# A change to a kernel

A Trainium2 kernel in raw Bass. Each change is traced through the code before it is run; then its result is given, and at the end why.

## The inputs

From the reference program:

~~~python
D_MODEL = 1024
BATCH = 1
SEQ = 256
DEPTH = 2
HEAD_DIM = 64
HEADS_PER_GROUP = 8
DILATION_GROUPS = ((128, 1), (512, 4), (2048, 16))
N_GROUPS = len(DILATION_GROUPS)
N_ATTN_HEADS = N_GROUPS * HEADS_PER_GROUP
QKV_WIDTH = N_ATTN_HEADS * HEAD_DIM
ATTN_OUT = HEADS_PER_GROUP * HEAD_DIM
CONV_WIDTH = D_MODEL
CONV_K = 3
D_FF = ((8 * D_MODEL // 3) + 127) // 128 * 128
IN_WIDTH = 3 * QKV_WIDTH + 3 * CONV_WIDTH + 2 * D_MODEL
NUM_BUCKETS = 32
MAX_DISTANCE = 2048
BLOCK = 128
N_SUB = 3
EPS = 1e-6
NEG_INF = -1e30
DEPTH_2 = 1
CHUNK = 64
N_HEADS = 16
N_KV_HEADS = 4
WINDOW = 128
WINDOW_CHUNKS = WINDOW // CHUNK
N_BUCKETS = 32
MAX_DISTANCE_2 = 128
LRU_WIDTH = D_MODEL
LRU_BLOCKS = 16
LRU_BLOCK = LRU_WIDTH // LRU_BLOCKS
CONV_WIDTH_2 = 4
LRU_C = 8.0
D_FF_2 = 2816
RMS_EPS = 1e-6
Q_W = N_HEADS * HEAD_DIM
KV_W = N_KV_HEADS * HEAD_DIM
IN_W = Q_W + 2 * KV_W + 2 * LRU_WIDTH
N_BRANCHES = 2
NEG_INF_2 = -1e30
_drawn_inputs = setup_inputs
def setup_inputs(seed=0):
    out = dict(first_inputs(seed))
    for name, value in second_inputs(seed + 1).items():
        if name != "x":
            out[name + "_2"] = value
    return out
def setup_inputs(seed=0):
    import zlib
    import numpy as np
    out = dict(_drawn_inputs(seed))
    spreads = {}
    factors = {'rg_a_b_2': 4.374, 'attn_sinks_2': 8.0, 'ffn2_post_g_2': 3.552}
    for name, (base, spread) in spreads.items():
        noise = np.random.default_rng([zlib.crc32(name.encode()), seed]).standard_normal(out[name].shape)
        drawn = base * np.exp(spread * noise) if base else spread * noise
        out[name] = __import__('jax').numpy.asarray(drawn.astype(out[name].dtype))
    for name, factor in factors.items():
        out[name] = (out[name] * factor).astype(out[name].dtype)
    return out
~~~

## The kernel

This version passes the check below. Parts that the changes do not touch are left out, as marked.

~~~python
import itertools
import math
from contextlib import ExitStack
import concourse.bass as bass
from concourse import mybir
F32 = mybir.dt.float32
F32R = mybir.dt.float32r
ALU = mybir.AluOpType
ACT = mybir.ActivationFunctionType
AX = mybir.AxisListType.X
P = 128
T = 256
D = 1024
KC = D // P
FF = 2816
UC = 256
NG = FF // UC
# ... lines 18 to 22 left out
ADA_UNITS = 3 * D // UC
STAGES = ("ffn", "mix1", "ffn", "ffn", "mix1", "ffn", "ffn", "mix2", "ffn")
UNITS = {"ffn": 3 * NG, "mix1": 48, "mix2": 34}
BASE = [sum(UNITS[k] for k in STAGES[:s]) for s in range(len(STAGES))]
# ... lines 27 to 51 left out
    k = n - BASE[s]
    if STAGES[s] != "ffn" or s == 6 or not LATE <= k <= LATE + 2:
        return n + 1
    return BASE[s] + (LATE + 3 if k == LATE else k)
def is_up(s, k):
    return STAGES[s] == "ffn" and k not in [down_unit(i) for i in range(NG)]
def slot_tables():
    slot, prev, full, last, free = [], [], [], {}, {}
    raws = [32, 32, 32]
    for s, kind in enumerate(STAGES):
        for k in range(UNITS[kind]):
            n = len(slot)
            if kind == "ffn" and k % 4 == 3 or kind != "ffn" and k == UNITS[kind] - 2:
                c = 3
            else:
                c = min(range(3), key=lambda q: free.get(q, -1))
            slot.append(c)
            prev.append(last.get(c, -1))
            last[c] = n
            free[c] = n + 3.5 if kind == "ffn" and k == LATE and s != 6 else n
            raws[n % 3] += 32 if is_up(s, k) else 16
            full.append(raws[n % 3])
# ... lines 74 to 81 left out
def ffn_ada(s):
# ... lines 83 to 86 left out
    units = [(p0, u) for u in range(u0, 12 if p1 > p0 else u1)] + [(p1, u) for u in range(u1 if p1 > p0 else 0)]
    units = iter(units)
    mid, end = [None] * NG, [None] * NG
    for i in range(1, NG):
        mid[i] = next(units)
        end[i] = next(units) if s == 0 and i in (4, 7) else None
    return mid, end
TWICE = [ada_no(*u) for u in ffn_ada(0)[1] if u]
def ada_full(n):
    return n + 3 - sum(k < n for k in TWICE)
MIX_ADA = (1, 3, 5, 6, 8, 10, 11, 13, 15)
TAIL_ADA = (0, 1, 3, 5, 7, 9, 11)
def mix_ada(s):
    return [(s, u) for u in range(8, 12)] + [(s + 1, u) for u in range(6)]
BARE = (5, 7)
def stat_events():
    ev = [("n", 0, t) for t in range(2)]
    for s in range(NORMS):
# ... lines 105 to 107 left out
            ev += [("n", s + 1, t) for t in range(2)] if s < 8 else []
        else:
            for t in range(2):
                ev += [("p", s, t)] if s == 6 else []
                ev += [("n", s + 1, t)]
    return {e: i for i, e in enumerate(ev)}
STAT = stat_events()
def by_act(Aq, t):
    return 4 if t == 0 and Aq <= 6 else 2
def evicted(Aq, t, j):
    tiles = [(q, u) for q in range(Aq) for u in range(2)] + [(Aq, u) for u in range(t)]
    if j < by_act(Aq, t):
        return "act", sum(by_act(*q) for q in tiles) + j + 1
    return "dve", sum(4 - by_act(*q) for q in tiles) + j - by_act(Aq, t) + 1
# ... lines 122 to 126 left out
def build(nc, a, out):
    ctx = ExitStack()
    with ctx:
        def sb(name, shape, dt=F32, where=None):
            return (where or ctx).enter_context(nc.sbuf_tensor(name, shape, dt))
        def sem(name):
            return ctx.enter_context(nc.semaphore(name))
        scr1 = nc.dram_tensor("bias_lines_1", (24, 384), F32, kind="Internal").ap()
        scr2 = nc.dram_tensor("bias_lines_2", (16, 384), F32, kind="Internal").ap()
        raw = sb("raw", [P, 4, 2048])
        hi = sb("hi", [P, 3, 2048], F32R)
        lo = sb("lo", [P, 3, 2048], F32R)
        x = sb("x", [P, 2, D])
        nh = sb("nh", [P, KC, T], F32R)
        nl = sb("nl", [P, KC, T], F32R)
        acc = sb("acc", [P, 3 * D])
        cH = sb("cH", [P, KC, T], F32R)
        cL = sb("cL", [P, KC, T], F32R)
        gate_b = sb("gate_b", [P, D])
        f1 = sb("f1", [P, 512])
        f2 = sb("f2", [P, 512])
        f3 = sb("f3", [P, 512])
# ... lines 149 to 159 left out
        rstd = sb("rstd", [P, len(STAT)])
# ... lines 161 to 167 left out
        with ExitStack() as r:
            S = sb("S", [P, 2, 768], F32, r)
# ... lines 170 to 172 left out
        with ExitStack() as r:
            w3 = sb("w3", [P, 2, 2048], F32R, r)
            ones_w = sb("ones_w", [P, P], F32, r)
            rowsq = sb("rowsq", [P, len(STAT), 4], F32, r)
# ... lines 177 to 179 left out
        with ExitStack() as r:
# ... lines 181 to 187 left out
        with ExitStack() as r:
# ... lines 189 to 191 left out
        with ExitStack() as r:
# ... lines 193 to 196 left out
        with ExitStack() as r:
            oH2 = sb("oH2", [P, KC, T], F32R, r)
            oL2 = sb("oL2", [P, KC, T], F32R, r)
            with ExitStack() as rr:
# ... lines 201 to 204 left out
            with ExitStack() as rr:
# ... lines 206 to 209 left out
        with ExitStack() as r:
            xn_a = sb("xn_a", [P, D], F32, r)
            ub_a = sb("ub_a", [P, KC, P], F32, r)
            ada_b = sb("ada_second", [P, 2 * D], F32, r)
            final_b = sb("final_b", [P, D], F32, r)
            sb("pad_b", [P, D], F32, r)
            xn_b = sb("xn_b", [P, D], F32, r)
# ... lines 217 to 221 left out
        def gate_home2(kind, j):
            return f2 if kind == "gc" else f3 if j % 2 else f1
# ... lines 224 to 226 left out
        wrg = raw[:, 3, :].rearrange("p (g c f) -> p g c f", g=2, c=KC)
# ... lines 228 to 237 left out
        hs = f3[:, :].rearrange("p (t f) -> p t f", t=2)
        sg = f1[:, :].rearrange("p (t f) -> p t f", t=2)
        PA = ctx.enter_context(nc.psum_tensor("PA", [P, 1024], F32))
        PB = ctx.enter_context(nc.psum_tensor("PB", [P, 1024], F32))
        PC = ctx.enter_context(nc.psum_tensor("PC", [P, 2048], F32))
        prod = [PA[:, 0:512], PA[:, 512:1024], PC[:, 1536:2048]]
        MOD = PB[:, 512:528]
        SC = PC[:, 0:1024]
        PT = PB[:, 0:768]
        OB = PC[:, 1024:1280]
        OT = PC[:, 1280:1536]
        RA = PB[:, 512:1024]
        RX = PC[:, 1536:2048]
        def pair(i):
            return PB if i % 2 else PA
        def turned(i):
            return pair(i)[:, :].rearrange("p (t x) -> p t x", t=2)[:, :, 0:UC].rearrange("p t (f q) -> p t f q", f=2)
        def by_tile(h):
            return h.rearrange("p f (t q) -> p t f q", t=2)
        raw_full = [sem(f"raw_full{i}") for i in range(4)]
        ada_full2 = sem("ada_full2")
        ada_d, ada_p, ada_used = sem("ada_d"), sem("ada_p"), sem("ada_used")
        first_low = sem("first_low")
        hi_done, lo_done, unit_done = sem("hi_done"), sem("lo_done"), sem("unit_done")
        gu0_done, d_done = sem("gu0_done"), sem("d_done")
        sil_done, h32_done, hT_done = sem("sil_done"), sem("h32_done"), sem("hT_done")
        hH_done, hL_done = sem("hH_done"), sem("hL_done")
        x_in, x_done, sq_done, std_done = sem("x_in"), sem("x_done"), sem("sq_done"), sem("std_done")
        xn_done, tn_done, ua_done, ud_done = sem("xn_done"), sem("tn_done"), sem("ua_done"), sem("ud_done")
        nh_done, nl_done = sem("nh_done"), sem("nl_done")
        rs_done = sem("rs_done")
        mod_done, mods_rdy = sem("mod_done"), sem("mods_rdy")
        gb_full, gate_mm, gate_rdy, fin_full = sem("gb_full"), sem("gate_mm"), sem("gate_rdy"), sem("fin_full")
        v_done = sem("v_done")
        b_full = [sem(f"b_full{i}") for i in range(2)]
        sc_done, lg_done, ex_done, t_done = sem("sc_done"), sem("lg_done"), sem("ex_done"), sem("t_done")
        pt_done, av_done, o_done = sem("pt_done"), sem("av_done"), sem("o_done")
        ot_done, oh_done, ol_done = sem("ot_done"), sem("oh_done"), sem("ol_done")
        cv_act, c32_done, cH_done = sem("cv_act"), sem("c32_done"), sem("cH_done")
        sg_done, m32_done = sem("sg_done"), sem("m32_done")
        mH_done, mL_done = sem("mH_done"), sem("mL_done")
        c_full, c_turned = sem("c_full"), sem("c_turned")
        in_full, rel_full, ones_rdy = sem("in_full"), sem("rel_full"), sem("ones_rdy")
        const_done, rowsT, vec_done, cs_done = sem("const_done"), sem("rowsT"), sem("vec_done"), sem("cs_done")
        lines_mm, lines_sb, lines_out = sem("lines_mm"), sem("lines_sb"), sem("lines_out")
        xc_done, rg_mm, gl_done = sem("xc_done"), sem("rg_mm"), sem("gl_done")
        lru_a, lru_v = sem("lru_a"), sem("lru_v")
        wrg_zero, wrg_full, sink_full = sem("wrg_zero"), sem("wrg_full"), sem("sink_full")
        b_rdy, kq_done, ks_done, cp_done = sem("b_rdy"), sem("kq_done"), sem("ks_done"), sem("cp_done")
        lam_a, lam_v = sem("lam_a"), sem("lam_v")
        out_full = sem("out_full")
        ada_v = a["ada_w"].rearrange("l (k p) f -> l p k f", p=P)
# ... lines 290 to 305 left out
        TAIL1 = [("ga", 0), ("ga", 1), ("ya", 0), ("gc", 0), ("yc", 0), ("gc", 1), ("yc", 1),
                 ("ga", 2), ("ga", 3), ("ya", 1), ("gc", 2), ("yc", 2), ("gc", 3), ("yc", 3)]
        TAIL2 = [(k, j) for j in range(4) for k in ("ga", "gc", "ya", "yc")]
        TAIL2 = TAIL2[:2] + TAIL2[4:5] + TAIL2[2:4] + TAIL2[5:]
        def tail_banks(tail, wide):
            n, out_ = 0, []
            for kind, j in tail:
                if kind == "ya" and wide:
                    out_.append(PC[:, 0:1024])
# ... lines 315 to 330 left out
        def d_ready(eng, s, t, h):
            if (t, h) == (1, 1):
                eng.wait_ge(unit_done, BASE[s] + UNITS[STAGES[s]])
            else:
                eng.wait_ge(d_done, 3 * s + 2 * t + h + 1)
        block = ctx.enter_context(nc.Block())
        @block.sync
        def _(sp):
            def load(n, *srcs):
                if n >= 3:
                    sp.wait_ge(lo_done, n - 2)
                elif n == 2:
                    sp.wait_ge(ada_p, 2)
                else:
                    sp.wait_ge(ada_d, 4 + n)
                dst = raw[:, n % 3, :].rearrange("p (k f) -> p k f", k=srcs[0].shape[1])
                w = srcs[0].shape[2]
                for g, src in enumerate(srcs):
                    sp.dma_start(dst[:, :, g * w:(g + 1) * w], src).then_inc(raw_full[n % 3], 16)
            def load_ada(unit):
                if unit is None:
                    return
                p, u = unit
                n = ada_no(p, u)
                src = ada_v[p // 3][:, :, (p % 3) * 3 * D + u * UC:(p % 3) * 3 * D + (u + 1) * UC]
                if n in TWICE:
                    if n == TWICE[0]:
                        sp.wait_ge(lines_out, 32)
                    else:
                        sp.wait_ge(ada_used, TWICE[0] + 1)
                    sp.dma_start(ada_b, src).then_inc(ada_full2, 16)
                    return
                if n == 0:
                    sp.wait_ge(ada_d, 6)
                else:
                    sp.wait_ge(ada_used, n - 1 if n - 1 in TWICE else n)
                sp.dma_start(raw[:, 3, :].rearrange("p (k f) -> p k f", k=KC), src).then_inc(raw_full[3], 16)
            def ffn(s, g_v, u_v, d_v):
                b = BASE[s]
                mid, end = ffn_ada(s)
                def up(i, kh):
                    rows_, c = slice(4 * kh, 4 * kh + 4), slice(i * UC, (i + 1) * UC)
# ... lines 373 to 388 left out
            def tail(s, at, units, srcs, wo, ada):
                for n, (kind, j) in enumerate(units):
                    view, c0, w = srcs[kind]
# ... lines 392 to 394 left out
                for j in range(4):
                    load(BASE[s] + at + len(units) + j, wo[:, 2 * j:2 * j + 2, :])
            def mixer(s, l):
# ... lines 398 to 403 left out
                for n in range(12):
                    c = n % 2 * QKV + n // 2 * UC
                    load(b + 6 + n, win_v[l][:, :, c:c + UC])
                    if n in MIX_ADA:
                        load_ada(mix_ada(s)[MIX_ADA.index(n) + 1])
                for n in range(12):
                    c = 3 * QKV + n % 3 * D + n // 3 * UC
                    load(b + 18 + n, win_v[l][:, :, c:c + UC])
                    if n + 12 in MIX_ADA:
                        load_ada(mix_ada(s)[MIX_ADA.index(n + 12) + 1])
                tail(s, TAIL_AT1, TAIL1,
                     {"ga": (win_v[l], 3 * QKV + 4 * D, UC), "ya": (wao_v[l], 0, 512),
                      "gc": (win_v[l], 3 * QKV + 3 * D, UC), "yc": (wco_v[l], 0, UC)}, wo_v[l], s + 1)
            for u in range(8):
                c = u % 4
                if u == 5:
                    sp.wait_ge(ada_p, 1)
                elif u >= 4:
                    sp.wait_ge(ada_d, (1, 0, 2, 3)[c])
                sp.dma_start(raw[:, c, :].rearrange("p (k f) -> p k f", k=KC),
                             ada_v[0][:, :, u * UC:(u + 1) * UC]).then_inc(raw_full[c], 16)
            for l in range(DEPTH):
                ffn(3 * l, wg_v[2 * l], wu_v[2 * l], wd_v[2 * l])
                mixer(3 * l + 1, l)
                ffn(3 * l + 2, wg_v[2 * l + 1], wu_v[2 * l + 1], wd_v[2 * l + 1])
            ffn(6, *[v[0] for v in ffn2_v[0]])
            for n, c in enumerate([5, 4, 0, 6, 1, 10, 7, 2, 11, 8, 3, 12, 9]):
                load(BASE[7] + n, win2_v[0][:, :, c * UC:(c + 1) * UC])
            load(BASE[7] + 13, wgate2_v[0][:, :, D:D + UC])
            load(BASE[7] + 14, win2_v[0][:, :, 13 * UC:14 * UC])
            tail(7, TAIL_AT2 + 1, TAIL2[1:],
                 {"ga": (wgate2_v[0], D, UC), "ya": (wao2_v[0], 0, UC), "gc": (wgate2_v[0], 0, UC),
                  "yc": (wlru_v[0], 0, UC)}, wo2_v[0], None)
            ffn(8, *[v[0] for v in ffn2_v[1]])
            for t in range(2):
                for h in range(2):
                    sp.wait_ge(x_done, x_ready(8, t, h))
                    sp.dma_start(out[t * P:(t + 1) * P, h * 512:(h + 1) * 512], x[:, t, h * 512:(h + 1) * 512])\
                        .then_inc(out_full, 16)
            sp.wait_ge(out_full, 64)
        @block.gpsimd
        def _(gp):
# ... lines 446 to 457 left out
            def load_gate(s):
                if s:
                    gp.wait_ge(x_done, x_ready(s - 1, 1, 1))
                if s < 6:
                    l, sub = divmod(s, 3)
                    src = a["ada_b"][l:l + 1, sub * 3 * D + 2 * D:sub * 3 * D + 3 * D]
                else:
                    src = a[("ffn1_post_g_2", "mix_post_g_2", "ffn2_post_g_2")[s - 6]]
                gp.dma_start(gate_b[:, :], src.to_broadcast([P, D])).then_inc(gb_full, 16)
# ... lines 467 to 492 left out
            for l in range(DEPTH):
# ... lines 494 to 499 left out
                if l == DEPTH - 1:
                    gp.dma_start(final_b[:, :], a["final_g"].rearrange("(o d) -> o d", o=1).to_broadcast([P, D]))\
# ... lines 502 to 504 left out
            gp.memset(raw[:, 3, :], 0.0).then_inc(wrg_zero, 1)
            gp.wait_ge(wrg_zero, 1)
            for g, name in enumerate(("rg_a_w_2", "rg_x_w_2")):
# ... lines 508 to 515 left out
        def _(act):
            A = nc.scalar.activation
            def split(n):
                act.wait_ge(raw_full[n % 3], RAW_FULL[n])
                if PREV[n] >= 0:
                    act.wait_ge(unit_done, finished(PREV[n]))
                A(parts_of(n)[0], raw[:, n % 3, :], ACT.Copy).then_inc(hi_done, 1)
# ... lines 523 to 525 left out
            def row_first(e, source, ready, k):
                E = STAT[e]
                ready(0)
                A(f2[:, :], source(0), ACT.Square, accum_out=rowsq[:, E, 0:1]).then_inc(sq_done, 1)
                act.wait_ge(sq_done, next(sums))
                A(rowsq[:, E, 2:3], rowsq[:, E, 0:1], ACT.Identity, scale=k / D,
                  bias=eps[:, (0 if k == 1.0 else 1):(1 if k == 1.0 else 2)]).then_inc(sq_done, 1)
                next(sums)
            def row_second(e, source, ready, k):
                E = STAT[e]
                ready(1)
                A(f2[:, :], source(1), ACT.Square, accum_out=rowsq[:, E, 1:2]).then_inc(sq_done, 1)
                act.wait_ge(sq_done, next(sums))
# ... lines 539 to 546 left out
            def final_stats(t):
                row_std(("f", 5, t), half_of(t), lambda h: act.wait_ge(x_done, x_ready(5, t, h)), 1.0)
            def next_stats(s, t):
                norm_x(s + 1, t, lambda h: act.wait_ge(x_done, x_ready(s, t, h, True)))
# ... lines 551 to 628 left out
            def ffn(s, fo):
                b = BASE[s]
                def silu(i, t):
# ... lines 632 to 635 left out
                    if s - 1 in BARE:
                        if i == 0:
                            act.wait_ge(rs_done, 2 * BARE.index(s - 1) + t + 1)
                        E = STAT[("n", s, t)]
                        A(sg[:, t, :], pair(i)[:, t * 512:t * 512 + UC], ACT.Silu, scale=rstd[:, E:E + 1])\
                            .then_inc(sil_done, 1)
                    else:
                        A(sg[:, t, :], pair(i)[:, t * 512:t * 512 + UC], ACT.Silu).then_inc(sil_done, 1)
# ... lines 644 to 696 left out
            def tail(s, at, units, banks, to_gate, gbias, mH, m32, n0, per_chunk):
                b = BASE[s] + at
                for n, (kind, j) in enumerate(units):
                    last = n == len(units) - 1
                    if n == 0:
                        per_chunk()
# ... lines 703 to 710 stand in the diff
                            A(dst[:, :], banks[n], ACT.Sigmoid).then_inc(sg_done, 1)
                        else:
                            for m in range(2):
                                c = gbias + (KC if kind == "ga" else 0) + 2 * j + m
                                i = A(dst[:, m * T:(m + 1) * T], banks[n][:, m * T:(m + 1) * T],
                                      ACT.Sigmoid, bias=vec[:, c:c + 1])
                            i.then_inc(sg_done, 1)
                    elif kind == "yc":
# ... lines 719 to 731 stand in the diff
            A(spare[:, :], eps[:, 0:1], ACT.Silu)
            act.wait_ge(c_turned, 1)
            A(cs[:, :], PA[:, 512:512 + KC], ACT.Silu).then_inc(cs_done, 1)
            act.dma_start(rows[0:72, 0, :], a["ada_b"][0].rearrange("(r f) -> r f", f=P)).then_inc(in_full, 16)
# ... lines 736 to 740 left out
            for n, name in enumerate(("ffn1_pre_g_2", "ffn1_post_g_2", "mix_pre_g_2", "mix_post_g_2",
# ... lines 742 to 745 left out
            for n, name in enumerate(("conv_b_2", "rg_a_b_2", "rg_x_b_2", "lru_lambda_2")):
# ... lines 747 to 769 left out
            def mixer(s, l):
# ... lines 771 to 788 left out
                def conv_high(j):
                    act.wait_ge(c32_done, l * 4 + j + 1)
                    A(cH[:, 2 * j:2 * j + 2, :].rearrange("p c t -> p (c t)"), f3[:, :], ACT.Copy)\
# ... lines 792 to 795 left out
                for j in range(4):
# ... lines 797 to 804 left out
                    A(f1[:, :], prod[0], ACT.Copy).then_inc(cv_act, 1)
# ... lines 806 to 814 left out
                gates = {0: f1, 1: f2, 2: f1, 3: f2}
                tail(s, TAIL_AT1, TAIL1, BANK1, lambda kind, j: gates[j] if kind == "ga" else f3, None,
# ... lines 817 to 913 left out
        def _(dve):
            V = nc.vector
            def split(n):
                dve.wait_ge(hi_done, n + 1)
                h, l = parts_of(n)
                V.tensor_tensor(l, raw[:, n % 3, :], h.bitcast(F32), ALU.subtract).then_inc(lo_done, 1)
# ... lines 920 to 930 left out
            def ada_unit(col, w, done):
                o = acc[:, col:col + UC]
                V.tensor_scalar(o, w[:, 0, :], cs[:, 0:1], None, ALU.mult)
                for k in range(1, KC):
                    dve.drain()
                    i = V.scalar_tensor_tensor(o, w[:, k, :], cs[:, k:k + 1], o, ALU.mult, ALU.add)
                i.then_inc(done, 1)
            def ada(unit):
# ... lines 939 to 941 left out
                if n in TWICE:
                    dve.wait_ge(ada_full2, (TWICE.index(n) + 1) * 16)
                    ada_unit(unit[1] * UC, ada_b, ada_used)
                else:
                    dve.wait_ge(raw_full[3], ada_full(n) * 16)
                    ada_unit(unit[1] * UC, raw[:, 3, :].rearrange("p (k f) -> p k f", k=KC), ada_used)
            def mods(p):
                l, s = divmod(p, 3)
                dve.wait_ge(mod_done, p + 1)
                V.tensor_tensor(modt[:, :], MOD, vec[:, l * 128 + s * 24:l * 128 + s * 24 + 16], ALU.add)
                dve.drain()
                g = V_NORM + l * 24 + s * 8
                V.scalar_tensor_tensor(nsc[:, :], modt[:, 8:16], 1.0, vec[:, g:g + KC], ALU.add, ALU.mult)\
                    .then_inc(mods_rdy, 1)
                dve.drain()
            def gates_in(p):
                dve.wait_ge(gate_mm, p + 1)
                dve.wait_ge(gb_full, (p + 1) * 16)
                V.tensor_tensor(gate_b[:, 0:512], PB[:, 0:512], gate_b[:, 0:512], ALU.add)
                V.tensor_tensor(gate_b[:, 512:1024], PB[:, 512:1024], gate_b[:, 512:1024], ALU.add)\
                    .then_inc(gate_rdy, 1)
            def recip(e):
                E = STAT[e]
                dve.wait_ge(std_done, E + 1)
                i = V.reciprocal(rstd[:, E:E + 1], rowsq[:, E, 3:4])
                if e[0] == "n" and e[1] - 1 in BARE:
                    i.then_inc(rs_done, 1)
                dve.drain()
                return rstd[:, E:E + 1]
            def normed(Aq, t):
                xn = norm_tiles(Aq)[0]
                rs = recip(("n", Aq, t))
                if t:
                    dve.wait_ge(tn_done, 4 * Aq + 2)
                elif Aq == 1:
                    dve.wait_ge(lines_out, 32)
                for h in range(2):
                    V.tensor_scalar(xn[:, h * 512:(h + 1) * 512], x[:, t, h * 512:(h + 1) * 512], rs, None, ALU.mult)\
                        .then_inc(xn_done, 1)
            def apply(Aq, t):
# ... lines 982 to 984 left out
                for c in range(4, KC):
                    src = PC[:, t * D + c * P:t * D + (c + 1) * P]
                    if shift is None:
                        i = V.tensor_scalar(ub[:, c, :], src, gain[:, c:c + 1], None, ALU.mult)
                    else:
                        i = V.tensor_scalar(ub[:, c, :], src, gain[:, c:c + 1], shift[:, c:c + 1], ALU.mult, ALU.add)
# ... lines 991 to 993 left out
                dve.drain()
# ... lines 995 to 1002 left out
            def add_gated(s, t, halves=(0, 1)):
                for h in halves:
                    xh = x[:, t, h * 512:(h + 1) * 512]
                    d_ready(dve, s, t, h)
                    dve.drain()
                    V.tensor_tensor(f1[:, :], PC[:, t * D + h * 512:t * D + (h + 1) * 512],
                                    gate_b[:, h * 512:(h + 1) * 512], ALU.mult)
                    dve.drain()
                    V.scalar_tensor_tensor(xh, f1[:, :], 1.0 if STAGES[s] == "mix1" else 0.5, xh,
                                           ALU.mult, ALU.add).then_inc(x_done, 1)
            def final_norm(t):
                rs = recip(("f", 5, t))
                if t == 0:
                    dve.wait_ge(fin_full, 16)
                for h in range(2):
# ... lines 1018 to 1040 stand in the diff
                    add_gated(s, 0)
                    midway()
                    normed(Aq, 0)
                    between()
                    mods(Aq)
# ... lines 1046 to 1052 left out
                elif s == 5:
# ... lines 1054 to 1066 left out
                    apply(Aq, 1)
                    behind()
                    recip(("n", Aq, 0))
                    recip(("n", Aq, 1))
                elif s == 6:
# ... lines 1072 to 1083 stand in the diff
                    add_postnorm(s, 0)
                    split(BASE[s + 1])
                    apply(Aq, 0)
                    split(BASE[s + 1] + 1)
                    add_postnorm(s, 1)
                    apply(Aq, 1)
                    behind()
                    recip(("n", Aq, 0))
                    recip(("n", Aq, 1))
                else:
                    early()
                    for t in range(2):
                        add_postnorm(s, t)
                if s < 5 or s == 6:
                    behind()
            def ffn(s, fo, first=None):
                b = BASE[s]
                mid, end = ffn_ada(s)
                def mult(i, t):
                    dve.wait_ge(sil_done, (fo * NG + i) * 2 + t + 1)
                    gate, value = sg[:, t, :], pair(i)[:, t * 512 + UC:(t + 1) * 512]
                    if s - 1 in BARE:
                        E = STAT[("n", s, t)]
                        V.scalar_tensor_tensor(hs[:, t, :], value, rstd[:, E:E + 1], gate, ALU.mult, ALU.mult)\
                            .then_inc(h32_done, 1)
                    else:
                        V.tensor_tensor(hs[:, t, :], value, gate, ALU.mult).then_inc(h32_done, 1)
# ... lines 1111 to 1119 left out
                mult(0, 0)
                mult(0, 1)
# ... lines 1122 to 1124 left out
                for i in range(1, NG - 1):
# ... lines 1126 to 1132 left out
                    mult(i, 0)
                    mult(i, 1)
# ... lines 1135 to 1143 left out
                mult(NG - 1, 0)
                mult(NG - 1, 1)
                low_tile(NG - 1, 0)
                return lambda: low_tile(NG - 1, 1)
            def tick(blk, st0, s0, k, buse, n=4):
                if k < n:
# ... lines 1150 to 1155 left out
                    elif s % 2 == 0:
# ... lines 1157 to 1159 left out
                    if blk == 1:
                        L = S[:, s % 2, 0:pr * w].rearrange("p (g n) -> p g n", g=pr)
                        b = B[:, h % 2, 0:pr * 256].rearrange("p (g n) -> p g n", g=pr)
                        V.tensor_tensor(L, SC[:, 0:pr * w].rearrange("p (g n) -> p g n", g=pr),
                                        b[:, :, ::-1] if w == 256 else b[:, :, 127::-1], ALU.add)
                        dve.drain()
                        V.reduce_max(negm[:, s % 4, 0:1], S[:, s % 2, 0:pr * w], AX, negate=True)\
                            .then_inc(lg_done, 1)
                    else:
                        b = B2[:, h % 2]
                        V.tensor_tensor(logits2(s), SC.rearrange("p (g n) -> p g n", g=2)[:, :, 256 - w:257],
                                        b[:, :, ::-1] if w == 256 else b[:, :, w::-1], ALU.add)
                        dve.drain()
                        V.reduce_max(negm[:, s % 4, :], logits2(s), AX, negate=True).then_inc(lg_done, 1)
                if 2 <= k:
# ... lines 1175 to 1178 left out
                    if blk == 1:
                        V.reciprocal(rinv[:, 0:1], ssum[:, s % 4, 0:1])
                        dve.drain()
                        h, t = s // 2, s % 2
                        V.tensor_scalar(otok[:, (h // 2) % 2, t, (h % 2) * HD:(h % 2 + 1) * HD],
                                        OB[:, (s % 2) * P:(s % 2) * P + HD], rinv[:, 0:1], None, ALU.mult)\
                            .then_inc(o_done, 1)
                    else:
                        V.reciprocal(rinv[:, :], ssum[:, s % 4, :])
                        dve.drain()
                        hp, t = s // 2, s % 2
                        for e in range(2):
                            i = V.tensor_scalar(otok[:, hp % 2, t, e * HD:(e + 1) * HD],
                                                OB[:, (s % 2) * P + e * HD:(s % 2) * P + (e + 1) * HD],
                                                rinv[:, e:e + 1], None, ALU.mult)
# ... lines 1194 to 1198 left out
            def tail(s, at, units, banks, to_gate, mH, mL, m32, ya, wide, n0, sg0, per_chunk, ada_):
                sgn = sg0
                b = BASE[s] + at
                for n, (kind, j) in enumerate(units):
# ... lines 1203 to 1207 left out
                    if kind in ("ga", "gc"):
                        sgn = sgn + 1
                    elif kind == "ya":
                        dve.wait_ge(sg_done, sgn)
                        if wide:
                            for e in range(2):
                                V.tensor_tensor(ya[:, e * 512:(e + 1) * 512], banks[n][:, e * 512:(e + 1) * 512],
                                                to_gate("ga", e)[:, :], ALU.mult)
                        else:
                            V.tensor_tensor(ya[:, :], banks[n], to_gate("ga", j)[:, :], ALU.mult)
                    else:
                        dve.wait_ge(sg_done, sgn)
                        V.tensor_tensor(m32[:, :], banks[n], to_gate("gc", j)[:, :], ALU.mult)
                        dve.drain()
# ... lines 1222 to 1235 stand in the diff
            for n, u in enumerate((0, 2, 3, 4, 5, 7)):
                if n == 3:
                    dve.wait_ge(rowsT, 1)
                    V.tensor_copy(vec[:, :], PA[:, 0:384]).then_inc(vec_done, 1)
                if n == 5:
                    normed(0, 0)
                dve.wait_ge(raw_full[u % 4], (u // 4 + 1) * 16)
                ada_unit(u * UC, raw[:, u % 4, :].rearrange("p (k f) -> p k f", k=KC), ada_d)
            mods(0)
            low_part(0, 0)
            lows(0, 0, (0, 1))
            low_part(0, 1)
            lows(0, 0, (2, 3))
            split(1)
            normed(0, 1)
            apply(0, 1)
            split(2)
            def small_terms():
                dve.wait_ge(lines_mm, 1)
                for g in range(4):
                    V.tensor_copy(lines[0:(16 if g == 3 else 8), g, :], PC[0:(16 if g == 3 else 8), g * 512:g * 512 + 384])
                dve.drain().then_inc(lines_sb, 1)
                dve.wait_ge(lam_a, 4)
                V.tensor_scalar(lamk[:, 4, :], lamk[:, 1, :], 1.0, None, ALU.add)
                dve.drain()
                V.tensor_scalar(lamk[:, 5, :], lamk[:, 4, :], -1.0, None, ALU.add)
                dve.drain()
                V.tensor_tensor(lamk[:, 5, :], lamk[:, 1, :], lamk[:, 5, :], ALU.subtract)
                V.reciprocal(lamk[:, 0, :], lamk[:, 4, :])
                dve.drain()
                V.tensor_tensor(lamk[:, 5, :], lamk[:, 5, :], lamk[:, 0, :], ALU.mult)
                V.tensor_tensor(lamk[:, 2, :], lamk[:, 2, :], lamk[:, 3, :], ALU.add)
                dve.drain()
                V.tensor_tensor(lamk[:, 2, :], lamk[:, 2, :], lamk[:, 5, :], ALU.add)
                dve.drain()
                V.tensor_scalar(lamk[:, 0, :], lamk[:, 2, :], -8.0, None, ALU.mult)
                dve.drain()
            def mixer(s, l):
# ... lines 1274 to 1282 left out
                def conv(j, taps):
                    for tap in taps:
                        if tap == 0:
                            for m in range(2):
                                V.tensor_scalar(f3[:, m * T:(m + 1) * T], cpad[:, m, 2:2 + T],
                                                cwl[:, 2 * j + m:2 * j + m + 1], None, ALU.mult)
                            continue
                        dve.drain()
                        for m in range(2):
                            V.scalar_tensor_tensor(f3[:, m * T:(m + 1) * T], cpad[:, m, 2 + tap:2 + tap + T],
                                                   cwl[:, tap * 8 + 2 * j + m:tap * 8 + 2 * j + m + 1],
                                                   f3[:, m * T:(m + 1) * T], ALU.mult, ALU.add)
                    if taps[-1] == 2:
                        dve.drain()
                        V.tensor_tensor(f3[:, :], f3[:, :], f1[:, :], ALU.mult).then_inc(c32_done, 1)
                def conv_low(j):
                    dve.wait_ge(cH_done, l * 4 + j + 1)
                    V.tensor_tensor(cL[:, 2 * j:2 * j + 2, :].rearrange("p c t -> p (c t)"), f3[:, :],
# ... lines 1301 to 1306 left out
                for j in range(4):
# ... lines 1308 to 1324 left out
                    V.tensor_tensor(cpad[:, :, 4:], prod[2].rearrange("p (c t) -> p c t", c=2),
                                    f2[:, :].rearrange("p (c t) -> p c t", c=2), ALU.mult)
                    tick(1, st0, 4 * j, 5, l * 4)
                    split(c + 5)
                gates = {0: f1, 1: f2, 2: f1, 3: f2}
                tail(s, TAIL_AT1, TAIL1, BANK1, lambda kind, j: gates[j] if kind == "ga" else f3,
# ... lines 1331 to 1333 left out
            def ffn_change(s, late, behind):
# ... lines 1335 to 1337 left out
                def early():
# ... lines 1339 to 1368 left out
            def lru(j, stage):
                if stage == 0:
# ... lines 1371 to 1375 left out
                    V.tensor_tensor(ig, ig, xc, ALU.mult).then_inc(lru_v, 1)
                elif stage == 1:
                    dve.wait_ge(lru_a, 3 * j + 2)
                    V.tensor_tensor(lw, ra, ra, ALU.mult)
                    dve.drain()
                    V.scalar_tensor_tensor(lw, lw, 1.0, lt, ALU.add, ALU.mult).then_inc(lru_v, 1)
                elif stage == 2:
                    dve.wait_ge(lru_a, 3 * j + 3)
                    V.tensor_tensor(lt, lt, ig, ALU.mult).then_inc(lru_v, 1)
                    dve.drain()
# ... lines 1386 to 1388 left out
                    dve.drain()
                    dve.wait_ge(gl_done, j + 1)
                    V.tensor_tensor(lw, lw, gl, ALU.mult).then_inc(lru_v, 1)
# ... lines 1392 to 1396 left out
            def conv2(j):
                after(b + 3 + 3 * j)
                V.tensor_copy(cpad[:, :, 4:], prod[1 - j % 2].rearrange("p (c t) -> p c t", c=2)).then_inc(cp_done, 1)
                dve.drain()
# ... lines 1401 to 1405 left out
                for tap in (1, 2, 3):
                    dve.drain()
# ... lines 1408 to 1441 left out
        def _(pe):
# ... lines 1443 to 1500 left out
            def turn_x(Aq, t):
                bare = Aq - 1 in BARE
                src = x[:, t, :] if bare else norm_tiles(Aq)[0]
                for h in range(2):
                    if bare:
                        pe.wait_ge(x_done, x_ready(Aq - 1, t, h, True))
                    else:
                        pe.wait_ge(xn_done, 4 * Aq + 2 * t + h + 1 - (4 if Aq > 6 else 0))
                    for c in range(4 * h, 4 * h + 4):
                        i = nc.tensor.transpose(PC[:, t * D + c * P:t * D + (c + 1) * P], src[:, c * P:(c + 1) * P],
                                                ident[:, :])
                    i.then_inc(tn_done, 1)
# ... lines 1513 to 1624 left out
            def tail(s, at, units, banks, oH, oL, wide_, first_unit, nka, taken, first_yc=None):
                for n, (kind, j) in enumerate(units):
# ... lines 1627 to 1629 left out
                    elif kind in ("ga", "gc"):
                        unit(k, banks[n], nh, nl)
                    elif kind == "ya":
                        pe.wait_ge(ol_done, taken)
                        unit(k, banks[n], oH, oL, nk=nka, cw=512 if wide_ else UC)
                    elif j == 0 and first_yc is not None:
# ... lines 1636 to 1638 left out
            def out_proj(s, mH, mL, n0):
                b = BASE[s] + UNITS[STAGES[s]] - 4
                def part(j, t):
                    arrive(b + j)
                    pe.wait_ge(mL_done, n0 + j + 1)
                    for h in range(2):
                        for kk in range(2):
                            m = tok3(PC[:, t * D + h * 512:t * D + (h + 1) * 512], b + j, kk * D + h * 512, 512,
# ... lines 1647 to 1657 left out
                for j in range(3):
# ... lines 1659 to 1661 left out
                    if j == (1 if s == 7 else 2):
                        turn_x(s + 1, 0)
# ... lines 1664 to 1667 left out
            pe.wait_ge(cs_done, 1)
            def rows_turned():
                pe.wait_ge(in_full, 18 * 16)
                for r in range(3):
                    i = nc.tensor.transpose(PA[:, r * P:(r + 1) * P], rows[:, r, :], ident[:, :])
                i.then_inc(rowsT, 1)
            def ada_cols_of(u):
                c = u % 4
                w = raw[:, c, :].rearrange("p (k f) -> p k f", k=KC)
                pe.wait_ge(raw_full[c], (u // 4 + 1) * 16)
                for f in range(2):
                    for k in range(KC):
                        i = MM(MOD[:, 2 * u + f:2 * u + f + 1], w[:, k, f * P:(f + 1) * P], cs[:, k:k + 1],
                               start=k == 0, stop=k == KC - 1, skip_group_check=True)
                i.then_inc(ada_p, 1)
            for n, u in enumerate((0, 2, 3, 4, 5, 7)):
                if n == 0:
                    ada_cols_of(1)
                    rows_turned()
                if n == 4:
                    ada_cols_of(6)
                if n == 5:
                    turn_x(0, 0)
                pe.wait_ge(ada_d, n + 1)
                for c in (2 * u, 2 * u + 1):
                    i = MM(MOD[:, c:c + 1], acc[:, c * P:(c + 1) * P], ones[:, 0:1], start=True, stop=True)
            i.then_inc(mod_done, 1)
            def bias_lines():
                pe.wait_ge(rel_full, 4 * 16)
                for g in range(3):
                    MM(PC[0:8, g * 512:g * 512 + 384], relt1[:, g * 8:(g + 1) * 8], oneh1[:, g * 384:(g + 1) * 384],
                       start=True, stop=True)
                MM(PC[0:16, 1536:1920], relt2[:, :], oneh2[:, :], start=True, stop=True).then_inc(lines_mm, 1)
            def mixer(s, l):
# ... lines 1702 to 1708 left out
                value(1, 0, s, lambda: turn_x(s, 1))
# ... lines 1710 to 1746 left out
            def values2(t, Aq):
                arrive(b)
                for k in range(KC):
                    need(Aq, t, k)
                    m = tok3(prod[0][:, t * UC:(t + 1) * UC], b, k * UC, UC, tile_of(nh, k, t), tile_of(nl, k, t),
# ... lines 1752 to 1754 left out
            turn_x(7, 1)
# ... lines 1756 to 1758 left out
            def bank_free(u):
                if u == 0:
                    pe.wait_ge(kq_done, 1)
                elif u == 13:
                    pe.wait_ge(lru_a, 3 * 3 + 1)
                elif SPREAD[u - 2] == "c":
                    pe.wait_ge(cp_done, (u - 2) // 3 + 1)
                elif SPREAD[u - 2] == "q":
                    pe.wait_ge(kq_done, (u - 2) // 3 + 3)
                elif SPREAD[u - 2] == "g":
# ... lines 1769 to 1851 left out
~~~

## The check

Each version is built for the chip and then run in the instruction-level simulator with its race detector on. The run must end, and the outputs must be finite and agree with the reference within bounds. A version can fail by a data race, a semaphore race, a deadlock, NaN or inf, wrong values, a read of memory that it has not written, or a refusal by the build. The simulator fills memory that was never written with NaN and refuses most reads of bytes that still belong to an earlier tile.

## Change 1, to the kernel above

~~~diff
--- before.py
+++ after.py
@@ -703,8 +703,8 @@
                     if last:
                         split(b + n + 3)
                     after(b + n)
-                    if last:
-                        split(b + n + 4)
+                    if kind == "yc" and not last:
+                        split(b + n + 3)
                     if kind in ("ga", "gc"):
                         dst = to_gate(kind, j)
                         if gbias is None:
@@ -719,13 +719,15 @@
                         act.wait_ge(m32_done, n0 + j + 1)
                         A(mH[:, 2 * j:2 * j + 2, :].rearrange("p c t -> p (c t)"), m32[:, :], ACT.Copy)\
                             .then_inc(mH_done, 1)
-                    if not last:
+                    if last:
+                        split(b + n + 4)
+                    elif kind != "yc":
                         split(b + n + 3)
                 A(spare[:, :], eps[:, 0:1], ACT.Sqrt)
             def mixer_behind(s):
                 def behind():
+                    split(BASE[s] + 2)
                     A(spare[:, :], eps[:, 0:1], ACT.Silu)
-                    split(BASE[s] + 2)
                 return behind
             act.dma_start(crow[:, :], a["c"].rearrange("l (r f) -> (l r) f", f=P)).then_inc(c_full, 16)
             act.wait_ge(const_done, 6)
@@ -1018,23 +1020,22 @@
                     xh = x[:, t, h * 512:(h + 1) * 512]
                     V.scalar_tensor_tensor(xh, xh, rs, final_b[:, h * 512:(h + 1) * 512], ALU.mult, ALU.mult)\
                         .then_inc(x_done, 1)
-            def post_scaled(s, t, h):
-                E = STAT[("p", s, t)]
-                d_ready(dve, s, t, h)
-                dve.drain()
-                V.scalar_tensor_tensor(f1[:, :], PC[:, t * D + h * 512:t * D + (h + 1) * 512], rstd[:, E:E + 1],
-                                       gate_b[:, h * 512:(h + 1) * 512], ALU.mult, ALU.mult)
-            def post_added(t, h):
-                xh = x[:, t, h * 512:(h + 1) * 512]
-                dve.drain()
-                V.tensor_tensor(xh, xh, f1[:, :], ALU.add).then_inc(x_done, 1)
-            def add_postnorm(s, t):
-                recip(("p", s, t))
+            def post_gained(s, t):
                 if t == 0:
                     dve.wait_ge(gb_full, (s + 1) * 16)
-                for h in range(2):
-                    post_scaled(s, t, h)
-                    post_added(t, h)
+                for h, f in enumerate((f1, f3)):
+                    d_ready(dve, s, t, h)
+                    V.tensor_tensor(f[:, :], PC[:, t * D + h * 512:t * D + (h + 1) * 512],
+                                    gate_b[:, h * 512:(h + 1) * 512], ALU.mult)
+            def post_added(s, t):
+                rs = recip(("p", s, t))
+                for h, f in enumerate((f1, f3)):
+                    xh = x[:, t, h * 512:(h + 1) * 512]
+                    V.scalar_tensor_tensor(xh, f[:, :], rs, xh, ALU.mult, ALU.add).then_inc(x_done, 1)
+            def add_postnorm(s, t):
+                dve.drain()
+                post_gained(s, t)
+                post_added(s, t)
             def change(s, early, midway, between, behind):
                 Aq = s + 1
                 if s < 5:
@@ -1072,12 +1073,10 @@
                     early()
                     add_postnorm(s, 0)
                     normed(Aq, 0)
-                    recip(("p", s, 1))
-                    post_scaled(s, 1, 0)
+                    dve.drain()
+                    post_gained(s, 1)
+                    post_added(s, 1)
                     apply(Aq, 0)
-                    post_added(1, 0)
-                    post_scaled(s, 1, 1)
-                    post_added(1, 1)
                     normed(Aq, 1)
                     apply(Aq, 1)
                 elif s == 7:
@@ -1222,14 +1221,13 @@
                         e = (j % 2) if wide else 0
                         V.tensor_tensor(m32[:, :], m32[:, :], ya[:, e * 512:(e + 1) * 512], ALU.add)\
                             .then_inc(m32_done, 1)
-                        if n == len(units) - 1:
-                            split(b + n + 3)
+                        split(b + n + 3)
                         dve.wait_ge(mH_done, n0 + j + 1)
                         V.tensor_tensor(mL[:, 2 * j:2 * j + 2, :].rearrange("p c t -> p (c t)"), m32[:, :],
                                         mH[:, 2 * j:2 * j + 2, :].rearrange("p c t -> p (c t)").bitcast(F32),
                                         ALU.subtract).then_inc(mL_done, 1)
                         dve.wait_ge(mL_done, n0 + j + 1)
-                    if n < len(units) - 1:
+                    if kind != "yc":
                         split(b + n + 3)
                 split(b + len(units) + 3)
             dve.wait_ge(cs_done, 1)
~~~

### Trace

1. Diff in order.
 - Hunk 1 (ACT `tail`): for a "yc" unit that is not last, `split(b + n + 3)` moves before the `m32_done` wait. For the last unit, `split(b + n + 4)` moves behind the mH copy. Touches raw, hi, hi_done, m32_done, mH_done.
 - Hunk 2: same tail, plus `mixer_behind`, where the split of unit 2 now precedes the dummy Silu into `spare`.
 - Hunk 3 (DVE): `post_scaled`/`post_added` become `post_gained` (PC times gate_b into f1 and f3) and `post_added` (scaled by rstd, added to x). Touches PC, f1, f3, gate_b, rstd, x, x_done.
 - Hunk 4: at s == 6 all of tile 1's update precedes `apply(Aq, 0)`.
 - Hunk 5 (DVE `tail`): every "yc" does its split before the `mH_done` wait.

2. Split order on both engines. With TAIL1, n=0 is ga: both split b+3 after it. n=4 (yc0): ACT splits b+7 and then copies mH; DVE writes m32, splits b+7 and waits for mH. n=5 (gc1): both split b+8. Last, n=13: ACT splits b+16, runs `after(b+13)`, copies mH, splits b+17. DVE splits b+16 in the yc branch; `if kind != "yc"` skips the second split; then `split(b + len(units) + 3)` = b+17. Each unit is split once, in order, so hi_done and lo_done counts still match `n + 1`. The second mixer's `TAIL2[3:]` also ends in yc: n=12 gives b+15, then b+13+3 = b+16.

3. Can the cycle close at n=4? ACT's `split(b+7)` needs raw_full and the release of the previous user of its slot. The load of b+7 needs lo_done b+5, the low split of unit b+4, issued on DVE before this yc. In the steady tail three slots rotate, so PREV is b+4, which `after(b + n)` has already waited for. Nothing needed here waits for mH. DVE's split needs hi_done b+8, which ACT now produces before waiting on m32. DVE's m32_done increment comes before its own split. No cycle.

4. The last two splits. For mix1, n=13 is k=43; split 46 uses slot 3 (`k == UNITS[kind] - 2`) and split 47 reuses the slot of 43, finished by `after`. ACT's mH copy now comes first; it needs m32_done, which DVE issues before waiting for hi_done of 46, and ACT's split of 46 precedes everything. DVE then waits mH_done, writes mL and asks for hi_done of 47, which ACT issues after mH. It completes.

5. Does the earlier split release a buffer too soon? Before, lo_done of b+n+3 also meant mL was written. On PE, `out_proj` still waits `mL_done, n0 + j + 1`, so the products do not rely on it. The bank read of yc, `V.tensor_tensor(m32[:, :], banks[n], ...)`, still precedes the DVE split. ACT's sigmoid reads precede its splits for ga and gc. ACT's yc touches no PSUM. The next m32 write follows `dve.wait_ge(mL_done, ...)`, and gate writes by ACT keep their place after the previous m32_done.

6. `mixer_behind`: spare is a dummy target and hi_done's sequence is unchanged by swapping a dummy activation. Closed.

7. Is every operand of `post_gained` legal? One input from PSUM (PC), one from SBUF (gate_b), fp32 output in SBUF; `post_added` takes f, a [P,1] scalar and x, all SBUF from partition 0. Two SBUF inputs start in the same quadrant.

8. Same-engine hazards. `add_postnorm` begins with `dve.drain()`. f1 and f3 are written back to back and are different buffers. `recip` then writes rstd and runs `dve.drain()`, which covers both f writes as well as rstd before `post_added` reads them. For s == 6, tile 1, the `dve.drain()` after `normed` separates the earlier reads of f1 and f3. `normed(7, 1)` starts with a recip drain after x is written. No missing drain.

9. f3 is new here. Who else uses it? At s = 6 and 8 it is `hs`, read by PE's transposes, and writing all 512 columns covers tile 1's hs too. `early()` comes first, and `ffn` returns `lambda: low_tile(NG - 1, 1)` as the late part. The body of `low_tile` is left out, but it forms the low part of the turned tile 1, so it must follow that transpose. f1 is `sg`, read only by DVE's `mult`. At s = 7 f3 is a gate home, read by DVE in its tail before this drain. The printed ACT `Square` writes go to f2, so not f1 or f3.

10. Order at s = 6: could `post_gained(6, 1)` hang? It waits d_ready for (1,0) and (1,1). The old `recip(("p", 6, 1))` stood in the same place before `apply(7, 0)`, and std_done for that statistic needs both halves through `ready(0)` and `ready(1)`. So nothing new is awaited before apply. STAT order is p60, n70, p61, n71, and DVE's recips keep it. x_done increments remain (0,0), (0,1), (1,0), (1,1).

11. Reuse of PC. PE's `turn_x(7, 0)` waits xn_done, issued after post_gained's reads, the recip drain and the wait for ACT's statistic. `turn_x(8, 0)` waits x_done, raised after both halves of PC were read, since `recip` drains between. gate_b's reload waits x_done for (1,1), also after its reads.

12. What went with the moved recip: formerly std_done was awaited before DVE touched PC. The p statistic must be taken from the down product, which lives in PC; the call passing that source is left out, but `row_first` and `row_second` do ACT `Square` on `source(0)` and `source(1)`. Now DVE reads the same bank after d_ready alone, at about the time ACT squares it. No value is at stake in the byte sense: both are reads. But the PSUM page of the Trainium skill states that ScalarE-read with VectorE-read on one bank and quadrant raises PSUM_COLLISION on the chip. So hardware would be at risk; whether the simulator's detector counts two reads is the open point.

13. Is there a hint in the passing code? OB is PC[1024:1280], with steps at `(s % 2) * P`, and OT is PC[1280:1536]: two alternating outputs and a third region share one bank. Alternation pays only if PE fills one half while DVE reads the other. The ordering waits there are left out, so this only suggests that byte overlap, rather than bank sharing, is what is tested.

14. Values. Old: (PC·rstd)·gate, then added. New: (PC·gate)·rstd + x. The difference is fp32 rounding. A separate 0.5 factor is not in the old post path either, so nothing is lost.

15. Weighing. Splits, semaphore counts, drains and buffer reuse all close. The riskiest new access is DVE's read of PC in `post_gained` beside ACT's `Square`; both only read, and later PE writes are held by xn_done or x_done after the recip's drain. A bank-conflict report on the two reads is the one likely failure. The forecast is a pass, with that reservation.

Verdict before the run: it passes the check (chance of passing: 62 in 100).

### Result

The version failed with a data race.

~~~text
PsumBankConflict: PSUM bank conflict (core 0): DVE READ(PC) and the earlier Activation READ(PC) both use PSUM bank 4, partitions 0-31, and nothing orders them: the earlier instruction is Activation instruction #836 and engine DVE is only synchronized with Activation instructions through #835.
Prior Instruction I-3080 : ACT Activation wait:S[d_done]>=19 out=[dt.float32@f2_set:[[512, 128], [1, 512]], dt.float32@rowsq_set+64:[[104, 128], [1, 1]]] in=[dt.float32@PC_set:[[2048, 128], [1, 512]], 0, 1, 0] func=ActivationFunctionType.Square  update:S[sq_done]++1
Current Instruction I-6715 : DVE TensorTensor wait:S[d_done]>=19 out=[dt.float32@f1_set:[[512, 128], [1, 512]]] in=[dt.float32@PC_set:[[2048, 128], [1, 512]], dt.float32@gate_b_set:[[1024, 128], [1, 512]]] op=AluOpType.mult 
~~~

## Trying a fix

Step 12 found this: `d_done` >= 19 is stage 6, tile 0, half 0, where ACT #836, the `Square`, and the DVE multiply both read bank 4. `post_gained` must first wait for `std_done` of its p statistic, covering all four stage, tile and half variants alike.

~~~diff
--- before.py
+++ after.py
@@ -1022,4 +1022,5 @@
                         .then_inc(x_done, 1)
             def post_gained(s, t):
+                dve.wait_ge(std_done, STAT[("p", s, t)] + 1)
                 if t == 0:
                     dve.wait_ge(gb_full, (s + 1) * 16)
~~~

The statistic's completion follows both Squares on ACT, so the PC reads become ordered in stages 6, 7 and 8. The wait stands where the old `recip` waited and `recip` repeats it harmlessly, so no new cycle should appear. Gain before scale, the two buffers and the moved splits all stay. The remaining risk is a hidden fault over `f3` or in the second mixer's tail, which the first run never reached. Chance of passing: 80 in 100.

The patched version passed the check.

The pass confirms that a wait on `std_done` before the PC reads closes the conflict; the patched version was not run on a chip. It over-orders: even half 0 waits for both Squares and the standard deviation, so the overlap of the gain products with the statistic is given up. "all four stage, tile and half variants" is false: stages 6 to 8, two tiles and two halves make twelve reads. `recip` repeats the wait.

## Why change 1 failed

The deciding rule is the PSUM page's: two engines on one bank and quadrant collide, reads against reads included, and on a chip colliding ScalarE and VectorE reads mostly return wrong data. Before the change, `recip(("p", s, t))` stood ahead of both reads, and its `std_done` wait follows both Squares. `d_ready` is no substitute, since PE's increment releases both readers.

The trace in hindsight. Step 12 found the pair, said "No value is at stake in the byte sense: both are reads." and then cited the page. It left open whether the simulator's detector counts two reads; the result shows that it does. The printed `A(f2[:, :], source(0), ACT.Square, ...)`, the `d_ready` in `post_gained` and the place of `recip` were enough to suspect the lost order, though the call that passes PC as the source is left out. The line that raises `std_done` is left out too; that it follows both Squares is inferred from the statistic's dependence on them, and the pass of the patched version agrees with it. The quoted clause is false for a chip, where the page gives wrong data for such reads.

Step 13 drew comfort from OB and OT sharing a bank. Their ordering waits are not printed, and sharing a bank under semaphores says nothing about unordered access. Step 15 ranked the pair as a reservation instead of the finding. Step 10 is right that nothing new is awaited, but it looked only for a hang at the moved `recip` and not for the order that it had given. The split counts of steps 2 to 4 recount correctly for TAIL1, and the pass of the patched version does not contradict them.

To carry over. When a statistic's wait moves behind a PSUM read, check what else accesses that bank and quadrant on another engine. If a ScalarE read and a VectorE read there are released by the same matmul semaphore and nothing else orders them, they can collide and need an order between them, even though neither writes.
